# A change to a kernel

A Trainium2 kernel in raw Bass. Each change is traced through the code before it is run; then its result is given, and at the end why.

## The inputs

From the reference program:

~~~python
D_MODEL = 1024
BATCH = 1
SEQ = 1024
DEPTH = 1
DEC_BATCH = 8
DEC_SEQ = 1
PAST_LEN = 8192
PAGE_SIZE = 128
MIX_WIDTH = D_MODEL
SSM_WIDTH = MIX_WIDTH // 2
CONV_WIDTH = MIX_WIDTH - SSM_WIDTH
SSM_GROUP = 16
N_SSM_GROUPS = SSM_WIDTH // SSM_GROUP
SSM_STATE = 64
CONV_K = 3
CONV_HEADS = 8
D_FF = 2816
IN_PROJ_WIDTH = SSM_WIDTH + 3 * CONV_WIDTH
EPS = 1e-6
DT_MIN = 1e-3
DT_MAX = 1e-1
kernel_name = "hymba_s5_shortconv_macaron_step"
~~~

The reference program's inputs, by name, type and shape:

~~~text
x_prompt: float32 [1, 1024, 1024]
x_sample: float32 [8, 1, 1024]
state_ssm_re: float32 [1, 8, 32, 64]
state_ssm_im: float32 [1, 8, 32, 64]
state_conv: float32 [1, 8, 2, 512]
ffn1_norm: float32 [1, 1024]
ffn1_w_gate: float32 [1, 1024, 2816]
ffn1_w_up: float32 [1, 1024, 2816]
ffn1_w_down: float32 [1, 2816, 1024]
mix_norm: float32 [1, 1024]
w_in: float32 [1, 1024, 2048]
ssm_lambda_re: float32 [1, 32, 64]
ssm_lambda_im: float32 [1, 32, 64]
ssm_log_dt: float32 [1, 32]
ssm_b_re: float32 [1, 32, 64, 16]
ssm_b_im: float32 [1, 32, 64, 16]
ssm_c_re: float32 [1, 32, 16, 64]
ssm_c_im: float32 [1, 32, 16, 64]
ssm_d: float32 [1, 512]
ssm_w_glu: float32 [1, 512, 512]
ssm_b_glu: float32 [1, 512]
conv_w: float32 [1, 3, 512]
w_out: float32 [1, 1024, 1024]
ffn2_norm: float32 [1, 1024]
ffn2_w_gate: float32 [1, 1024, 2816]
ffn2_w_up: float32 [1, 1024, 2816]
ffn2_w_down: float32 [1, 2816, 1024]
final_norm: float32 [1024]
~~~

## The kernel

This version passes the check below. Parts that the changes do not touch are left out, as marked.

~~~python
from contextlib import ExitStack
import numpy as np
import concourse.bass as bass
from concourse import mybir
F32 = mybir.dt.float32
F32R = mybir.dt.float32r
ALU = mybir.AluOpType
ACT = mybir.ActivationFunctionType
P = 128
D = 1024
DC = D // P
SEQ = 1024
DEC = 8
S8 = 8
NK = SEQ // S8
NT = SEQ + DEC
TB = 3
TW = NT // TB
QW = TW // 4
XN = TB * DC
FF = 2816
NF = FF // P
W = 512
WC = W // P
# ... lines 25 to 31 left out
YC = DEC + NK
# ... lines 33 to 37 left out
class Unit:
    def __init__(self, slot, before):
        self.slot, self.before = slot, before
    def full(self, bank):
        return 3 * self.before + bank + 1
    def at(self, step):
# ... lines 44 to 62 stand in the diff
    add("buffer", 1)
# ... lines 64 to 71 left out
    for j in range(4):
        add(("y", j), j % 2)
    add("states", 0)
# ... lines 75 to 87 stand in the diff
WEIGHTED += [("glu", j) for j in range(WC)]
# ... lines 89 to 94 stand in the diff
def hybrid_trunk(nc, a, o):
    ctx = ExitStack()
    def sb(name, shape, dt=F32, stack=ctx):
        return stack.enter_context(nc.sbuf_tensor(name, shape, dt))
    def sem(name):
        return ctx.enter_context(nc.semaphore(name))
    def dram(name, shape):
        return nc.dram_tensor(name, shape, F32, kind="Internal").ap()
    with ctx:
        HT = sb("HT", [P, DC, NT])
        RAW = sb("RAW", [P, 3, D])
        WH = sb("WH", [P, 3, D], F32R)
        WL = sb("WL", [P, 3, D], F32R)
        IDENT = sb("IDENT", [P, P])
        ONES = sb("ONES", [P, P])
        S = sb("S", [P, NT])
        T = sb("T", [P, NT])
        GAIN = sb("GAIN", [P, 3, DC])
        EPSC = sb("EPSC", [P, 1])
# ... lines 114 to 119 left out
        RQ = sb("RQ", [QW, 2 * TB, 4])
# ... lines 121 to 131 left out
        HH = sb("HH", [P, 2, NT], F32R)
        HL = sb("HL", [P, 2, NT], F32R)
# ... lines 134 to 139 left out
        R = sb("R", [P, NT])
# ... lines 141 to 157 left out
        XH = sb("XH", [P, DC, NT], F32R)
        XL = sb("XL", [P, DC, NT], F32R)
# ... lines 160 to 186 left out
        AB = [[ctx.enter_context(nc.psum_tensor(f"bank{s}{b}", [P, 512], F32)) for b in range(3)] for s in range(2)]
        DB = [ctx.enter_context(nc.psum_tensor(f"bank_down{b}", [P, 512], F32)) for b in range(2)]
        UD = dram("u_scratch", [W, NT])
# ... lines 190 to 192 left out
        banks_full = [sem("banks_full_0"), sem("banks_full_1")]
        banks_free = [sem("banks_free_0"), sem("banks_free_1")]
        raw_full = [sem(f"raw_full_{s}") for s in range(3)]
        w_hi = [sem(f"w_hi_{s}") for s in range(3)]
        w_split = [sem(f"w_split_{s}") for s in range(3)]
# ... lines 198 to 202 left out
        x_in = [sem(f"x_in_{s}") for s in range(S8 + 1)]
# ... lines 204 to 207 left out
        diag_x = sem("diag_x")
        xt_full = sem("xt_full")
        xt_free = sem("xt_free")
# ... lines 211 to 217 stand in the diff
        sums_done = sem("sums_done")
        rt_done = sem("rt_done")
# ... lines 220 to 225 stand in the diff
        b_in = sem("b_in")
# ... lines 227 to 259 left out
        def cols(tb):
# ... lines 261 to 267 stand in the diff
        x_rows = a["x_prompt"].rearrange("b (k s) d -> (b k) s d", s=S8)
        xs_rows = a["x_sample"].rearrange("b t d -> (b t) d")
        w_in = a["w_in"][0]
        def columns(w, n, k=DC):
            return w.rearrange("(c p) m -> p c m", p=P)[:, 0:k, n * P:(n + 1) * P] if isinstance(n, int) \
                else w.rearrange("(c p) m -> p c m", p=P)[:, 0:k, bass.ds(n * P, P)]
        def weights_of(name):
            what, j = name
            if what == "glu":
                return columns(a["ssm_w_glu"][0], j, WC)
            first = {"u": 0, "xc": W, "gb": 2 * W, "gc": 3 * W}[what] // P
            return columns(w_in, first + j)
        def down_rows(w, f):
            return w[f * P:(f + 1) * P, :] if isinstance(f, int) else w[bass.ds(f * P, P), :]
        @block.sync
        def _(sp):
# ... lines 284 to 314 stand in the diff
            def store_u(j):
                unit = UNITS[("u", j)]
                sp.wait_ge(banks_free[unit.slot], unit.full(2))
# ... lines 318 to 336 left out
            ug = UD.rearrange("(g c) n -> c g n", c=C16)
# ... lines 338 to 368 left out
            sp.wait_ge(banks_full[unit.slot], unit.full(2))
# ... lines 370 to 378 left out
            sp.dma_start(o["conv_prompt"][0, 0], VO[DEC:DEC + 2, :]).then_inc(small_out, 16)
# ... lines 380 to 388 stand in the diff
            sp.dma_start(GF[:, :], a["final_norm"].rearrange("(o d) -> o d", o=1).to_broadcast([P, D])).then_inc(gf_in, 16)
            y_rows = o["y_prompt"].rearrange("b (k s) d -> (b k) s d", s=S8)
            for s in range(S8 + 1):
# ... lines 392 to 399 left out
        def _(pe):
            def product3(out, wh, wl, xh, xl, first, last):
                pe.matmul(out, wh, xh, start=first, stop=False)
                pe.matmul(out, wh, xl, start=False, stop=False)
                return pe.matmul(out, wl, xh, start=False, stop=last)
            def bank_wait(unit, b):
                if isinstance(unit.before, int) and unit.before == 0:
# ... lines 407 to 412 stand in the diff
                else:
# ... lines 414 to 429 stand in the diff
                    if x_wait is not None:
                        pe.wait_ge(*x_wait[tb])
                    bank_wait(unit, tb)
                    if down is not None:
                        pe.wait_ge(h_ready, 3 * down[0] + tb + 1)
# ... lines 435 to 486 stand in the diff
                    step(i * 2 + 1, 0)
                    step(i * 2 + 2, 1)
                step(NF - 1, 0)
            pe.wait_ge(const_done, 3)
            def x_transpose(s):
                pe.wait_ge(x_in[s], 16)
                for h in range(2):
                    if s > 0:
                        pe.wait_ge(xt_free, 2 * s + h - 1)
                    for c in range(4 * h, 4 * h + 4):
# ... lines 497 to 499 left out
                        else:
# ... lines 501 to 512 stand in the diff
                for s in spreads:
                    x_spread(s)
            def parameters():
                pe.wait_ge(par_set, 3)
                pe.wait_ge(xt_free, 2 * (S8 + 1))
# ... lines 518 to 527 left out
            x_next((3,), (2,))
# ... lines 529 to 537 stand in the diff
                bank_wait(unit, b)
# ... lines 539 to 541 left out
                last.then_inc(banks_full[unit.slot], 1)
            for n in range(8, 12):
                unit, b = UNITS[("tab", n // 3)], n % 3
                bank_wait(unit, b)
# ... lines 546 to 604 left out
            last.then_inc(banks_full[unit.slot], 3)
# ... lines 606 to 610 left out
            for j in range(WC):
                project(UNITS[("glu", j)], WEIGHTS[("glu", j)], ZH, ZL, WC, x_wait=zw if j == 0 else None)
                if j >= 1:
# ... lines 614 to 620 stand in the diff
            for tb in range(TB):
                down_block(d, d % 2, tb)
            for s in range(S8 + 1):
                unit = UNITS[("out", s)]
                bank_wait(unit, 2)
                last_col = (s + 1) * NK if s < S8 else NT
                pe.wait_ge(down_free, TILES * d + DC * -(-last_col // TW))
# ... lines 628 to 631 left out
                last.then_inc(banks_full[unit.slot], 3)
        @block.scalar
        def _(act):
# ... lines 635 to 641 stand in the diff
            def h_hi(d, par, tb, wait):
# ... lines 643 to 645 left out
                act.activation(HH[:, par, cols(tb)], T[:, cols(tb)], ACT.Copy).then_inc(hi_done, 1)
            def upper(k, i):
# ... lines 648 to 654 stand in the diff
                        act.wait_ge(down_free, TILES * d + DC * tb + c + 1)
                        if i >= 3:
                            block, q = divmod(i - 3, DC)
                            act.wait_ge(acc_done, (DC - 1) * (TB * (k - 1) + block) + max(q, 1))
                        act.activation(SQ[:, (i % 3) * TW:(i % 3 + 1) * TW], HT[:, c, cols(tb)], ACT.Square
                                       ).then_inc(sq_done, 1)
# ... lines 661 to 672 stand in the diff
                squares(0, 0, DC)
                squares(1, 0, 5)
# ... lines 675 to 704 stand in the diff
                        h_hi(f + down, par, tb, (banks_free[1], uu.at(f).full(tb)))
                def step(f, par):
                    split_hi(1, f + wu, unit=uu.at(f - 1))
                    if isinstance(f, int) and f == 1:
# ... lines 709 to 719 stand in the diff
# ... lines 720 to 730 left out
# ... lines 731 to 741 stand in the diff
# ... lines 742 to 744 left out
                act.activation(JUNK[0:m, :], src, ACT.Square, accum_out=SS[0:m, s, 0:1]).then_inc(sq_x, 1)
                act.wait_ge(sq_x, s + 1)
# ... lines 747 to 756 stand in the diff
            split_hi(0, 0)
# ... lines 758 to 763 stand in the diff
# ... lines 764 to 770 left out
            for s in range(6, S8 + 1):
# ... lines 772 to 804 stand in the diff
                act.wait_ge(banks_full[unit.slot], unit.full(b))
                take(act, unit, b)
                if n < 8:
                    act.activation(WT[:, 2 * n:2 * n + 2, :, :].rearrange("p g r n -> p (g r n)"), AB[unit.slot][b][:, :],
                                   ACT.Copy).then_inc(banks_free[unit.slot], 1)
                else:
                    if n == 8:
                        act.wait_ge(disc_p, 5)
                    src = AB[unit.slot][b][0:32, :].rearrange("p (g n) -> p g n", n=P)
# ... lines 814 to 828 left out
            for c in range(WC):
# ... lines 830 to 842 left out
                if c == 0:
                    for n, items in enumerate(V_BANKS):
# ... lines 845 to 847 left out
                        src = AB[vu.slot][b][:, 0:len(items) * YC].rearrange("p (q n) -> p q n", n=YC)
# ... lines 849 to 887 left out
            for j in range(WC):
                unit = UNITS[("glu", j)]
                for tb in range(TB):
                    act.wait_ge(banks_full[unit.slot], unit.full(tb))
# ... lines 892 to 894 left out
                    act.activation(S[:, cols(tb)], AB[unit.slot][tb][:, 0:TW], ACT.Sigmoid, bias=BG[:, j:j + 1]
                                   ).then_inc(banks_free[unit.slot], 1)
                for tb in range(TB):
# ... lines 898 to 911 stand in the diff
                m = NK if s < S8 else DEC
                act.wait_ge(banks_full[unit.slot], unit.full(2))
# ... lines 914 to 922 left out
        def _(dve):
            def f(t):
                return t.bitcast(F32)
            def split_lo(slot, n, k=DC):
                dve.wait_ge(w_hi[slot], n + 1)
                dve.tensor_tensor(WL[:, slot, 0:k * P], RAW[:, slot, 0:k * P], f(WH[:, slot, 0:k * P]), ALU.subtract
                                  ).then_inc(w_split[slot], 1)
            def h_lo(d, par, tb):
                dve.wait_ge(hi_done, 3 * d + tb + 1)
                dve.tensor_tensor(HL[:, par, cols(tb)], T[:, cols(tb)], f(HH[:, par, cols(tb)]), ALU.subtract
                                  ).then_inc(h_ready, 1)
# ... lines 934 to 941 left out
            def add_block(d, tb, scale=0.5):
                for j in range(DC):
                    add_tile(d, tb, j, scale)
# ... lines 945 to 954 stand in the diff
                    dve.reciprocal(RQ[:, n, :], RQ[:, n, :]).then_inc(rcp_done, 1)
                    dve.wait_ge(rcp_done, n + 1)
                    for q in range(4):
                        at = tb * TW + q * QW
                        dve.tensor_scalar(R[0:QW, at:at + QW], IDENT[0:QW, 0:QW], RQ[:, n, q:q + 1], None, ALU.mult
                                          ).then_inc(diag_done, 1)
                for tb in range(TB):
                    for j in range(DC):
                        add_tile(d, tb, j, scale)
                        if tb > 0 and j == 5:
# ... lines 965 to 978 stand in the diff
                    dve.wait_ge(banks_full[1], uu.at(n).full(tb))
                    dve.wait_ge(banks_free[0], ug.at(n).full(tb))
# ... lines 981 to 987 stand in the diff
                    split_lo(1, n + wu)
                    split_lo(2, n + (down - 1))
                    for tb in range(TB):
                        add_block(n + (down - 1), tb)
                        mul(n, tb)
                        if tb == 0:
# ... lines 994 to 1001 stand in the diff
# ... lines 1002 to 1012 left out
                split_lo(1, n + wu)
                split_lo(2, n + down - 1)
# ... lines 1015 to 1025 stand in the diff
                    last = dve.tensor_copy(LRI[:, n, :], DB[0][:, 32 * n:32 * n + GP])
# ... lines 1027 to 1029 left out
                for ri in range(2):
                    dve.wait_ge(par_full, 2 + ri)
                    for g2 in range(2):
                        half = slice(g2 * NS, (g2 + 1) * NS)
                        src = DB[1 - ri][half, :].rearrange("p (g e c) -> p g e c", e=2, c=C16)[:, :, g2, :]
                        dve.tensor_scalar(CA[half, :, ri, 0:C16], src, (1.0, -1.0)[ri], None, ALU.mult).then_inc(c_done, 1)
# ... lines 1036 to 1038 left out
            def x_tile(s):
# ... lines 1040 to 1047 left out
                dve.tensor_scalar(R[0:m, s * P:s * P + m], IDENT[0:m, 0:m], RS[0:m, s:s + 1], None, ALU.mult
                                  ).then_inc(diag_x, 1)
# ... lines 1050 to 1065 stand in the diff
            x_scaled(1, 5)
# ... lines 1067 to 1078 stand in the diff
                    split_lo(2, DOWNC)
            unit = UNITS[("tab", 3)]
            dve.wait_ge(banks_free[unit.slot], unit.full(2))
# ... lines 1082 to 1152 left out
            for j in range(WC):
                unit = UNITS[("glu", j)]
                for tb in range(TB):
                    dve.wait_ge(banks_free[unit.slot], unit.full(tb))
                    dve.wait_ge(h_ready, 3 * (DOWNS + j - 1) + tb + 1)
# ... lines 1158 to 1161 left out
                if j < 2:
                    next_lo(("glu", j + 2))
# ... lines 1164 to 1176 stand in the diff
            for s in range(S8 + 1):
# ... lines 1178 to 1181 left out
                dve.tensor_tensor(SS[0:m, s, 0:1], SS[0:m, s, 0:1], SS[0:m, s, 1:2], ALU.add).then_inc(ss_sum, 1)
# ... lines 1183 to 1194 left out
        def _(pool):
# ... lines 1196 to 1203 left out
            pool.memset(ONES[:, :], 1.0).then_inc(const_done, 1)
            pool.memset(EPSC[:, :], EPS).then_inc(const_done, 1)
# ... lines 1206 to 1212 left out
                           ).then_inc(par_in, 16)
# ... lines 1214 to 1224 stand in the diff
                        i, n = DC * tb + c, TB * (k - 1) + tb
                        pool.wait_ge(sq_done, XN * (k - 1) + i + 1)
                        square = lambda j: SQ[:, (j % 3) * TW:(j % 3 + 1) * TW]
                        if c == 1:
                            ins = pool.tensor_tensor(R[:, cols(tb)], square(i - 1), square(i), ALU.add)
                        else:
                            pool.wait_ge(acc_done, (DC - 1) * n + c - 1)
                            ins = pool.tensor_tensor(R[:, cols(tb)], R[:, cols(tb)], square(i), ALU.add)
                        ins.then_inc(acc_done, 1)
                lower(k, 0, XN)
# ... lines 1235 to 1238 left out
            for ri, name in enumerate(("ssm_c_re", "ssm_c_im")):
                src = a[name][0].rearrange("(q g) c p -> (g c) q p", q=4)
# ... lines 1241 to 1415 left out
    for name, shape in _OUTS:
# ... lines 1417 to 1420 left out
~~~

## The check

Each version is built for the chip and then run in the instruction-level simulator with its race detector on. The run must end, and the outputs must be finite and agree with the reference within bounds. A version can fail by a data race, a semaphore race, a deadlock, NaN or inf, wrong values, a read of memory that it has not written, or a refusal by the build. The simulator fills memory that was never written with NaN and refuses most reads of bytes that still belong to an earlier tile. The race detector takes semaphore waits and drains, with what follows from them, as order. Queue order serves between TensorE's matmuls and transposes, except in the row-tile case below; on another engine it does not order a compute instruction's write after an earlier compute instruction's read, whatever the distance. It also counts as data races, when nothing orders them, two engines on one PSUM bank and 32-partition quadrant, reads included; two matmuls from different row tiles of one tiling mode into one bank and quadrant; and two Pool instructions in which different Q7 cores both read or both write the same 16 partitions, the cores being counted from each operand's start partition. A wait on an engine's compute instruction covers its earlier compute instructions. Most reads of SBUF or PSUM bytes last written under another tensor's name are refused, padding included.

## Change 1, to the kernel above

~~~diff
--- before.py
+++ after.py
@@ -44,19 +44,22 @@
         return Unit(self.slot, self.before + step)
 def plan():
     units, used, weights, loaded = {}, [0, 0], {}, [0, 0, 0]
-    def add(name, slot, weighted=False, times=1):
+    def weigh(name, slot, times=1):
+        weights[name] = (slot, loaded[slot])
+        loaded[slot] += times
+    def add(name, slot, weighted=False, times=1, weights_in=None):
         units[name] = Unit(slot, used[slot])
         used[slot] += times
         if weighted:
-            weights[name] = loaded[slot]
-            loaded[slot] += times
-    for n in range(3):
-        add(("rms", n), 1)
+            weigh(name, slot if weights_in is None else weights_in, times)
     add("gate1", 0, True, NF)
     add("up1", 1, True, NF)
-    add("norm2", 1)
-    for j in range(WC):
-        add(("u", j), j % 2, True)
+    weigh("down1", 2, NF - 1)
+    weigh("last1", 0)
+    for j, slot in enumerate((2, 1, 0, 1)):
+        add(("u", j), j % 2, True, weights_in=slot)
+    weigh("downc", 2, WC)
+    weigh("downs", 2, WC - 1)
     for n in range(4):
         add(("tab", n), n % 2)
     add("carried", 0)
@@ -75,13 +78,21 @@
     add("vout", 1)
     for j in range(WC):
         add(("glu", j), j % 2, True)
-    add("norm3", 1)
+    weigh("last_s", 1)
+    weigh("up2_first", 2)
+    weigh("down2", 2, NF - 1)
     add("gate2", 0, True, NF)
-    add("up2", 1, True, NF)
+    add("up2", 1)
+    weigh("up2_rest", 1, NF - 1)
+    used[1] += NF - 1
+    weigh("last2", 0)
     for s in range(S8 + 1):
         add(("out", s), s % 2)
     return units, weights
 UNITS, WEIGHTS = plan()
+FIRST_UP = {"1": WEIGHTS["up1"], "2": WEIGHTS["up2_first"]}
+UP = {"1": WEIGHTS["up1"][1], "2": WEIGHTS["up2_rest"][1] - 1}
+GATE = {"1": WEIGHTS["gate1"][1], "2": WEIGHTS["gate2"][1]}
 WEIGHTED = [("u", j) for j in range(WC)]
 for _c in range(WC):
     WEIGHTED += [("xc", _c), ("gc", _c), ("gb", _c)]
@@ -89,6 +100,9 @@
 DOWN1, DOWNC, DOWNS, DOWN2 = 0, NF, NF + WC, NF + 2 * WC
 ND = 2 * NF + 2 * WC
 TILES = TB * DC
+def down_weights(d):
+    special = {NF - 1: "last1", DOWNS + WC - 1: "last_s", ND - 1: "last2"}
+    return WEIGHTS[special[d]] if isinstance(d, int) and d in special else (2, d)
 V_ITEMS = 2 * GP
 V_BANKS = [list(range(b, min(b + 3, V_ITEMS))) for b in range(0, V_ITEMS, 3)]
 Y_BANKS = [[0, 1, 2], [3, 4, 5], [6, 7]]
@@ -211,7 +225,7 @@
         par_full = sem("par_full")
         par_free = sem("par_free")
         xn_hi = sem("xn_hi")
-        xn_ready = sem("xn_ready")
+        xn_low = [sem("xn_low_pool"), sem("xn_low_dve")]
         xn_tmp = sem("xn_tmp")
         sq_done = sem("sq_done")
         acc_done = sem("acc_done")
@@ -220,6 +234,8 @@
         rcp_done = sem("rcp_done")
         diag_done = sem("diag_done")
         const_done = sem("const_done")
+        spread_full = sem("spread_full")
+        spread_free = sem("spread_free")
         gain_in = sem("gain_in")
         consts_in = sem("consts_in")
         c_in = sem("c_in")
@@ -261,7 +277,22 @@
             return slice(tb * TW, (tb + 1) * TW)
         def ring(i):
             return (S, T)[i % 6 // 3][:, (i % 3) * TW:(i % 3 + 1) * TW]
+        def x_bank(s):
+            if s < 6:
+                return AB[1][1 + s % 2], s - 2 if s >= 2 else None
+            return AB[1][2], s - 1
+        def by_dve(i):
+            return i % 3 == 2
+        def low_count(k, i):
+            if by_dve(i):
+                return xn_low[1], XN // 3 * k + (i + 1) // 3
+            return xn_low[0], XN // 3 * 2 * k + (i + 1) - (i + 1) // 3
+        def wait_xn(eng, k):
+            eng.wait_ge(*low_count(k, XN - 2))
+            eng.wait_ge(*low_count(k, XN - 1))
         def take(eng, unit, bank=0):
+            if isinstance(unit.before, int) and 3 * unit.before + bank == 0:
+                return
             eng.wait_ge(banks_free[unit.slot], 3 * unit.before + bank)
         def last_tile(d):
             return TILES * (d + 1)
@@ -284,31 +315,35 @@
             def load(slot, n, src):
                 if not (isinstance(n, int) and n == 0):
                     sp.wait_ge(w_split[slot], n)
-                k = src.shape[1] if slot < 2 else DC
-                dst = RAW[:, slot, 0:k * P]
-                if slot < 2:
-                    dst = dst.rearrange("p (c m) -> p c m", m=P)
+                dst = RAW[:, slot, :]
+                if len(src.shape) == 3:
+                    dst = dst.rearrange("p (c m) -> p c m", m=P)[:, 0:src.shape[1]]
                 sp.dma_start(dst, src).then_inc(raw_full[slot], 16)
             def load_named(name):
-                load(UNITS[name].slot, WEIGHTS[name], weights_of(name))
+                load(*WEIGHTS[name], weights_of(name))
             for s in range(2):
                 sp.dma_start(X[:, s, :], x_rows[:, s, :]).then_inc(x_in[s], 16)
             load(0, 0, columns(a["ffn1_w_gate"][0], 0))
             for s in range(2, S8):
                 sp.dma_start(X[:, s, :], x_rows[:, s, :]).then_inc(x_in[s], 16)
+                if s == 3:
+                    load(1, 0, columns(a["ffn1_w_up"][0], 0))
             sp.dma_start(XD[:, :], xs_rows).then_inc(x_in[S8], 16)
-            load(1, 0, columns(a["ffn1_w_up"][0], 0))
             sp.dma_start(o["conv_sample"][0, :, 0, :], a["state_conv"][0, :, 1, :]).then_inc(small_out, 16)
             load(2, 0, down_rows(a["ffn1_w_down"][0], 0))
             def ffn_rest(which, wg, wu, wd, down):
-                with sp.Fori(1, NF) as f:
-                    load(0, f + WEIGHTS["gate" + which], columns(wg, f))
-                    load(1, f + WEIGHTS["up" + which], columns(wu, f))
+                with sp.Fori(1, NF - 1) as f:
+                    load(0, f + GATE[which], columns(wg, f))
+                    load(1, f + UP[which], columns(wu, f))
                     load(2, f + down, down_rows(wd, f))
+                f = NF - 1
+                load(0, f + GATE[which], columns(wg, f))
+                load(1, f + UP[which], columns(wu, f))
+                load(*WEIGHTS["last" + which], down_rows(wd, f))
             ffn_rest("1", a["ffn1_w_gate"][0], a["ffn1_w_up"][0], a["ffn1_w_down"][0], DOWN1)
             for j in range(2):
                 load_named(("u", j))
-            sp.wait_ge(xn_ready, 2 * XN)
+            wait_xn(sp, 1)
             for ri, name in enumerate(("state_ssm_re", "state_ssm_im")):
                 sp.dma_start(CARR[:, ri, :], a[name][0].rearrange("b (g e) p -> (b g) (e p)", e=2)).then_inc(carr_in, 16)
             sp.dma_start(CBUF[:, :], a["state_conv"][0].rearrange("b r c -> (b r) c")).then_inc(carr_in, 16)
@@ -380,9 +415,9 @@
             for j in range(2, WC):
                 load_named(("glu", j))
                 load(2, DOWNS + j - 1, down_rows(a["w_out"][0], j - 1))
-            load(0, WEIGHTS["gate2"], columns(a["ffn2_w_gate"][0], 0))
-            load(2, DOWNS + 3, down_rows(a["w_out"][0], 3))
-            load(1, WEIGHTS["up2"], columns(a["ffn2_w_up"][0], 0))
+            load(*WEIGHTS["gate2"], columns(a["ffn2_w_gate"][0], 0))
+            load(*WEIGHTS["last_s"], down_rows(a["w_out"][0], 3))
+            load(*WEIGHTS["up2_first"], columns(a["ffn2_w_up"][0], 0))
             load(2, DOWN2, down_rows(a["ffn2_w_down"][0], 0))
             ffn_rest("2", a["ffn2_w_gate"][0], a["ffn2_w_up"][0], a["ffn2_w_down"][0], DOWN2)
             sp.wait_ge(small_out, 16 * 7)
@@ -407,6 +442,7 @@
                     return
                 pe.wait_ge(banks_free[unit.slot], 3 * unit.before + b - 2)
             def down_tile(d, par, tb, j):
+                slot = down_weights(d)[0]
                 tile = TILES * d + DC * tb + j
                 if isinstance(d, int) and d == 0 and tb == 0 and j < 2:
                     pe.wait_ge(par_free, 3)
@@ -414,16 +450,18 @@
                     pe.wait_ge(down_free, tile - 1)
                 out = DB[(DC * tb + j) % 2][:, 0:TW]
                 m = slice(j * P, (j + 1) * P)
-                product3(out, WH[:, 2, m], WL[:, 2, m], HH[:, par, cols(tb)], HL[:, par, cols(tb)], True, True
+                product3(out, WH[:, slot, m], WL[:, slot, m], HH[:, par, cols(tb)], HL[:, par, cols(tb)], True, True
                          ).then_inc(down_full, 1)
             def down_start(d):
-                pe.wait_ge(w_split[2], d + 1)
+                slot, n = down_weights(d)
+                pe.wait_ge(w_split[slot], n + 1)
             def down_block(d, par, tb):
                 pe.wait_ge(h_ready, 3 * d + tb + 1)
                 for j in range(DC):
                     down_tile(d, par, tb, j)
-            def project(unit, weight, xh=XH, xl=XL, k=DC, x_wait=None, xn=None, down=None, after={}):
-                pe.wait_ge(w_split[unit.slot], weight + 1)
+            def project(unit, weight, xh=XH, xl=XL, k=DC, x_wait=None, down=None):
+                slot, number = weight
+                pe.wait_ge(w_split[slot], number + 1)
                 if down is not None:
                     down_start(down[0])
                 for tb in range(TB):
@@ -435,52 +473,65 @@
                     out = AB[unit.slot][tb][:, 0:TW]
                     for c in range(k):
                         m = slice(c * P, (c + 1) * P)
-                        if xn is not None:
-                            pe.wait_ge(xn_ready, XN * xn + DC * tb + c + 1)
-                        last = product3(out, WH[:, unit.slot, m], WL[:, unit.slot, m], xh[:, c, cols(tb)],
+                        last = product3(out, WH[:, slot, m], WL[:, slot, m], xh[:, c, cols(tb)],
                                         xl[:, c, cols(tb)], c == 0, c == k - 1)
                         if c == k - 1:
                             last.then_inc(banks_full[unit.slot], 1)
                         if down is not None:
                             down_tile(down[0], down[1], tb, c)
-                        if (tb, c) in after:
-                            after[tb, c]()
-            def norm_sums(unit, k, tb):
-                bank_wait(unit, tb)
+            def project_two(units, weights, k, after):
+                for slot, number in weights:
+                    pe.wait_ge(w_split[slot], number + 1)
+                for tb in range(TB):
+                    for unit in units:
+                        bank_wait(unit, tb)
+                    for group in (((0, 1),) if tb < TB - 1 else ((0,), (1,))):
+                        for c in range(DC):
+                            m = slice(c * P, (c + 1) * P)
+                            if group[0] == 0:
+                                pe.wait_ge(*low_count(k, DC * tb + c))
+                            for n in group:
+                                slot = weights[n][0]
+                                last = product3(AB[units[n].slot][tb][:, 0:TW], WH[:, slot, m], WL[:, slot, m],
+                                                XH[:, c, cols(tb)], XL[:, c, cols(tb)], c == 0, c == DC - 1)
+                                if c == DC - 1:
+                                    last.then_inc(banks_full[units[n].slot], 1)
+                            if (tb, c) in after:
+                                after[tb, c]()
+            def norm_sums(free, k, tb):
+                pe.wait_ge(banks_free[free.slot], free.full(tb))
                 pe.wait_ge(acc_done, (DC - 1) * (TB * (k - 1) + tb + 1))
                 for q in range(4):
                     at = tb * TW + q * QW
-                    last = pe.matmul(AB[unit.slot][tb][0:QW, TW + q:TW + q + 1], R[:, at:at + QW], ONES[:, 0:1],
+                    last = pe.matmul(AB[1][tb][0:QW, TW + q:TW + q + 1], R[:, at:at + QW], ONES[:, 0:1],
                                      start=True, stop=True)
                 last.then_inc(sums_done, 1)
-            def norm_spread(unit, k, tb):
+            def norm_spread(k, tb):
                 for q in range(4):
                     at = tb * TW + q * QW
                     pe.wait_ge(diag_done, 4 * (TB * (k - 1) + tb) + q + 1)
-                    last = pe.matmul(AB[unit.slot][tb][:, q * QW:(q + 1) * QW], ONES[0:QW, :], R[0:QW, at:at + QW],
+                    last = pe.matmul(AB[1][tb][:, q * QW:(q + 1) * QW], ONES[0:QW, :], R[0:QW, at:at + QW],
                                      start=True, stop=True)
-                last.then_inc(banks_full[unit.slot], 1)
-            def last_down(d, unit, k):
+                last.then_inc(spread_full, 1)
+            def last_down(d, free, k):
                 down_start(d)
                 for tb in range(TB):
                     pe.wait_ge(h_ready, 3 * d + tb + 1)
                     for j in range(DC):
                         down_tile(d, d % 2, tb, j)
                         if tb > 0 and j == 4:
-                            norm_sums(unit, k, tb - 1)
+                            norm_sums(free, k, tb - 1)
                         if tb > 0 and j == DC - 1:
-                            norm_spread(unit, k, tb - 1)
-                return {(0, 3): lambda: norm_sums(unit, k, TB - 1), (1, 0): lambda: norm_spread(unit, k, TB - 1)}
-            def ffn(which, down, xn, after, between):
+                            norm_spread(k, tb - 1)
+                return {(0, 3): lambda: norm_sums(free, k, TB - 1), (1, 0): lambda: norm_spread(k, TB - 1)}
+            def ffn(which, down, k, after, between):
                 ug, uu = UNITS["gate" + which], UNITS["up" + which]
-                wg, wu = WEIGHTS["gate" + which], WEIGHTS["up" + which]
-                project(ug, wg, xn=xn, after=after)
-                project(uu, wu)
+                project_two((ug, uu), (WEIGHTS["gate" + which], FIRST_UP[which]), k, after)
                 if between is not None:
                     between()
                 def step(f, par):
-                    project(ug.at(f), f + wg)
-                    project(uu.at(f), f + wu, down=(f + (down - 1), par))
+                    project(ug.at(f), (0, f + GATE[which]))
+                    project(uu.at(f), (1, f + UP[which]), down=(f + (down - 1), par))
                 step(1, 0)
                 step(2, 1)
                 with pe.Fori(1, (NF - 2) // 2) as i:
@@ -501,12 +552,13 @@
                             last = pe.transpose(DB[h][:, (c % 4) * DEC:(c % 4 + 1) * DEC], XD[:, m], IDENT[0:DEC, 0:DEC])
                     last.then_inc(xt_full, 1)
             def x_spread(s):
-                unit, b = UNITS[("rms", s // 3)], s % 3
                 m = P if s < S8 else DEC
-                bank_wait(unit, b)
+                bank, earlier = x_bank(s)
+                if earlier is not None:
+                    pe.wait_ge(spread_free, earlier + 1)
                 pe.wait_ge(diag_x, s + 1)
-                pe.matmul(AB[unit.slot][b][:, 0:m], ONES[0:m, :], R[0:m, s * P:s * P + m], start=True, stop=True
-                          ).then_inc(banks_full[unit.slot], 1)
+                pe.matmul(bank[:, 0:m], ONES[0:m, :], R[0:m, s * P:s * P + m], start=True, stop=True
+                          ).then_inc(spread_full, 1)
             def x_next(transposes, spreads):
                 for s in transposes:
                     x_transpose(s)
@@ -529,9 +581,10 @@
             x_next((4,), (3,))
             ffn("1", DOWN1, 0, {(0, DC - 1): lambda: x_next((5, 6), (4, 5)), (1, DC - 1): lambda: x_next((7, 8), (6, 7, 8))},
                 parameters)
-            after = last_down(DOWN1 + NF - 1, UNITS["norm2"], 1)
-            for j in range(WC):
-                project(UNITS[("u", j)], WEIGHTS[("u", j)], xn=1 if j == 0 else None, after=after if j == 0 else {})
+            after = last_down(DOWN1 + NF - 1, UNITS["up1"].at(NF - 1), 1)
+            project_two((UNITS[("u", 0)], UNITS[("u", 1)]), (WEIGHTS[("u", 0)], WEIGHTS[("u", 1)]), 1, after)
+            for j in range(2, WC):
+                project(UNITS[("u", j)], WEIGHTS[("u", j)])
             pe.wait_ge(disc_p, 4)
             for n in range(8):
                 unit, b = UNITS[("tab", n // 3)], n % 3
@@ -614,7 +667,7 @@
                     down_start(DOWNS + j - 1)
                     for tb in range(TB):
                         down_block(DOWNS + j - 1, (j - 1) % 2, tb)
-            after = last_down(DOWNS + 3, UNITS["norm3"], 2)
+            after = last_down(DOWNS + 3, UNITS[("glu", 3)], 2)
             ffn("2", DOWN2, 2, after, None)
             d = DOWN2 + NF - 1
             down_start(d)
@@ -635,7 +688,7 @@
             def split_hi(slot, n, k=DC, unit=None, down=None):
                 act.wait_ge(raw_full[slot], (n + 1) * 16)
                 if unit is not None:
-                    act.wait_ge(banks_full[slot], unit.full(2))
+                    act.wait_ge(banks_full[unit.slot], unit.full(2))
                 if down is not None:
                     act.wait_ge(down_full, last_tile(down))
                 act.activation(WH[:, slot, 0:k * P], RAW[:, slot, 0:k * P], ACT.Copy).then_inc(w_hi[slot], 1)
@@ -648,7 +701,10 @@
                 tb, c = divmod(i, DC)
                 act.wait_ge(xn_tmp, XN * k + i + 1)
                 act.activation(XH[:, c, cols(tb)], ring(i), ACT.Copy).then_inc(xn_hi, 1)
-            def norm(unit, k, d, free_unit):
+            def spread(n, columns, src):
+                act.wait_ge(spread_full, n + 1)
+                act.activation(R[:, columns], src, ACT.Copy).then_inc(spread_free, 1)
+            def norm(k, d, free_unit):
                 def squares(tb, first, last):
                     for c in range(first, last):
                         i = DC * tb + c
@@ -661,12 +717,10 @@
                 def root(tb):
                     n = TB * (k - 1) + tb
                     act.wait_ge(sums_done, n + 1)
-                    act.activation(RQ[:, n, :], AB[unit.slot][tb][0:QW, TW:TW + 4], ACT.Sqrt, bias=EPSC[0:QW, :],
+                    act.activation(RQ[:, n, :], AB[1][tb][0:QW, TW:TW + 4], ACT.Sqrt, bias=EPSC[0:QW, :],
                                    scale=1.0 / D).then_inc(rt_done, 1)
-                def spread(tb):
-                    act.wait_ge(banks_full[unit.slot], unit.full(tb))
-                    take(act, unit, tb)
-                    act.activation(R[:, cols(tb)], AB[unit.slot][tb][:, 0:TW], ACT.Copy).then_inc(banks_free[unit.slot], 1)
+                def spread_block(tb):
+                    spread(S8 + 1 + TB * (k - 1) + tb, cols(tb), AB[1][tb][:, 0:TW])
                 def uppers(first, last):
                     for i in range(first, last):
                         upper(k, i)
@@ -675,30 +729,29 @@
                 root(0)
                 squares(1, 5, DC)
                 squares(2, 0, 1)
-                spread(0)
+                spread_block(0)
                 squares(2, 1, 5)
                 root(1)
                 squares(2, 5, DC)
-                spread(1)
+                spread_block(1)
                 for u in free_unit:
                     act.wait_ge(banks_full[u.slot], u.full(2))
                 uppers(0, 6)
                 root(2)
                 uppers(6, DC + 3)
-                spread(2)
+                spread_block(2)
                 uppers(DC + 3, XN)
-            def ffn(which, down, last_next):
+            def ffn(which, down):
                 ug, uu = UNITS["gate" + which], UNITS["up" + which]
-                wg, wu = WEIGHTS["gate" + which], WEIGHTS["up" + which]
-                def silu(f, d):
-                    if isinstance(f, int) and f == 0:
-                        take(act, ug)
-                    for tb in range(TB):
+                wg, wu = GATE[which], UP[which]
+                def silu(f, blocks=range(TB)):
+                    for tb in blocks:
                         act.wait_ge(banks_full[0], ug.at(f).full(tb))
                         if not (isinstance(f, int) and f == 0):
                             act.wait_ge(banks_free[1], uu.at(f - 1).full(tb))
                         else:
-                            act.wait_ge(xn_ready, XN if down == 0 else 3 * XN)
+                            take(act, ug, tb)
+                            wait_xn(act, 0 if down == 0 else 2)
                         act.activation(S[:, cols(tb)], AB[0][tb][:, 0:TW], ACT.Silu).then_inc(banks_free[0], 1)
                 def uppers(f, par):
                     for tb in range(TB):
@@ -709,11 +762,12 @@
                         split_hi(2, down) if down == 0 else split_hi(2, down, down=down - 1)
                     else:
                         split_hi(2, f + (down - 1), down=f + (down - 2))
-                    silu(f, f + down)
+                    silu(f)
                     split_hi(0, f + (wg + 1), unit=ug.at(f))
                     uppers(f, par)
-                silu(0, down)
+                silu(0, (0, 1))
                 split_hi(0, wg + 1, unit=ug)
+                silu(0, (2,))
                 uppers(0, 0)
                 if down == 0:
                     act.wait_ge(lri_done, 3)
@@ -731,11 +785,9 @@
                 f = NF - 1
                 split_hi(1, f + wu, unit=uu.at(f - 1))
                 split_hi(2, f + (down - 1), down=f + (down - 2))
-                silu(f, f + down)
-                if last_next is not None:
-                    split_hi(0, last_next, unit=ug.at(f))
+                silu(f)
+                split_hi(0, WEIGHTS["last" + which][1], unit=ug.at(f))
                 uppers(f, 1)
-                split_hi(2, f + down, down=f + down - 1)
             act.wait_ge(const_done, 3)
             def x_rms(s):
                 src, m = (X[:, s, :], P) if s < S8 else (XD[:, :], DEC)
@@ -747,10 +799,8 @@
                 act.activation(RS[0:m, s:s + 1], SS[0:m, s, 0:1], ACT.Sqrt, bias=EPSC[0:m, :], scale=1.0 / D
                                ).then_inc(sqrt_x, 1)
             def x_spread(s):
-                unit, b = UNITS[("rms", s // 3)], s % 3
                 m = P if s < S8 else DEC
-                act.wait_ge(banks_full[unit.slot], unit.full(b))
-                act.activation(R[:, s * P:s * P + m], AB[unit.slot][b][:, 0:m], ACT.Copy).then_inc(banks_free[unit.slot], 1)
+                spread(s, slice(s * P, s * P + m), x_bank(s)[0][:, 0:m])
             x_rms(0)
             x_rms(1)
             x_spread(0)
@@ -758,6 +808,7 @@
             for s in range(2, 5):
                 x_rms(s)
                 x_spread(s - 1)
+            split_hi(1, 0)
             for i in range(DC):
                 upper(0, i)
             x_rms(5)
@@ -772,33 +823,35 @@
                 x_spread(s)
             for i in range(2 * DC, XN):
                 upper(0, i)
-            split_hi(1, 0)
-            ffn("1", DOWN1, WEIGHTS[("u", 0)])
-            split_hi(1, WEIGHTS[("u", 1)], unit=UNITS["up1"].at(NF - 1))
+            ffn("1", DOWN1)
+            split_hi(*WEIGHTS[("u", 0)], down=DOWN1 + NF - 2)
+            split_hi(*WEIGHTS[("u", 1)], unit=UNITS["up1"].at(NF - 1))
             act.wait_ge(disc_p, 4)
-            norm(UNITS["norm2"], 1, NF - 1, [UNITS["gate1"].at(NF - 1), UNITS["up1"].at(NF - 1)])
+            norm(1, NF - 1, [UNITS["gate1"].at(NF - 1), UNITS["up1"].at(NF - 1)])
             def evict(unit, tb, dst):
                 act.wait_ge(banks_full[unit.slot], unit.full(tb))
                 take(act, unit, tb)
                 act.activation(dst[:, cols(tb)], AB[unit.slot][tb][:, 0:TW], ACT.Copy).then_inc(banks_free[unit.slot], 1)
             def next_split(name):
                 i = WEIGHTED.index(name)
-                slot = UNITS[name].slot
-                before = [w for w in WEIGHTED[:i] if UNITS[w].slot == slot]
+                slot, number = WEIGHTS[name]
+                before = [w for w in WEIGHTED[:i] if WEIGHTS[w][0] == slot]
                 k = WC if name[0] == "glu" else DC
-                split_hi(slot, WEIGHTS[name], k, unit=UNITS[before[-1]])
+                split_hi(slot, number, k, unit=UNITS[before[-1]])
             for j in range(WC):
                 unit = UNITS[("u", j)]
                 dst = (S, T)[j % 2]
                 if j >= 2:
                     act.wait_ge(u_out[j - 2], 16)
                 if j == 0:
-                    act.wait_ge(xn_ready, 2 * XN)
+                    split_hi(*WEIGHTS[("u", 2)], down=DOWN1 + NF - 1)
+                    wait_xn(act, 1)
                 for tb in range(TB):
                     evict(unit, tb, dst)
-                next_split(WEIGHTED[j + 2])
                 if j == 0:
-                    split_hi(2, DOWNC, down=DOWNC - 1)
+                    split_hi(2, DOWNC, unit=unit)
+                else:
+                    next_split(WEIGHTED[j + 2])
             act.wait_ge(down_full, last_tile(DOWN1 + NF - 1))
             for n in range(12):
                 unit, b = UNITS[("tab", n // 3)], n % 3
@@ -898,14 +951,14 @@
                     h_hi(DOWNS + j, j % 2, tb, (gate_done, 3 * j + tb + 1))
                 if j < 2:
                     next_split(("glu", j + 2))
+                if j == 3:
+                    split_hi(*WEIGHTS["last_s"], unit=UNITS[("glu", 3)])
                 if j >= 1:
                     split_hi(2, DOWNS + j, down=DOWNS + j - 1)
                 if j == 2:
-                    split_hi(0, WEIGHTS["gate2"], unit=UNITS[("glu", 2)])
-                if j == 3:
-                    split_hi(1, WEIGHTS["up2"], unit=UNITS[("glu", 3)])
-            norm(UNITS["norm3"], 2, DOWNS + 3, [UNITS[("glu", 3)]])
-            ffn("2", DOWN2, None)
+                    split_hi(*WEIGHTS["gate2"], unit=UNITS[("glu", 2)])
+            norm(2, DOWNS + 3, [UNITS[("glu", 3)]])
+            ffn("2", DOWN2)
             act.wait_ge(h_ready, 3 * ND)
             for s in range(S8 + 1):
                 unit = UNITS[("out", s)]
@@ -945,10 +998,21 @@
             def scaled(k, i):
                 tb, c = divmod(i, DC)
                 if i >= 6:
-                    dve.wait_ge(xn_ready, XN * k + i - 5)
+                    dve.wait_ge(*low_count(k, i - 6))
                 dve.scalar_tensor_tensor(ring(i), HT[:, c, cols(tb)], GAIN[:, k, c:c + 1], R[:, cols(tb)], ALU.mult,
                                          ALU.mult).then_inc(xn_tmp, 1)
-            def norm(unit, k, d, scale):
+            def lower(k, i):
+                tb, c = divmod(i, DC)
+                dve.wait_ge(xn_hi, XN * k + i + 1)
+                dve.tensor_tensor(XL[:, c, cols(tb)], ring(i), f(XH[:, c, cols(tb)]), ALU.subtract
+                                  ).then_inc(xn_low[1], 1)
+            def normalised(k, tb):
+                for i in range(DC * tb, DC * (tb + 1) + 2):
+                    if i < DC * (tb + 1):
+                        scaled(k, i)
+                    if i - 2 >= DC * tb and by_dve(i - 2):
+                        lower(k, i - 2)
+            def norm(k, d, scale):
                 def diagonals(tb):
                     n = TB * (k - 1) + tb
                     dve.wait_ge(rt_done, n + 1)
@@ -965,14 +1029,13 @@
                             diagonals(tb - 1)
                 dve.wait_ge(h_ready, 3 * d + 3)
                 for tb in range(TB):
-                    dve.wait_ge(banks_free[unit.slot], unit.full(tb))
-                    for c in range(DC):
-                        scaled(k, DC * tb + c)
+                    dve.wait_ge(spread_free, S8 + 1 + TB * (k - 1) + tb + 1)
+                    normalised(k, tb)
                     if tb == 0:
                         diagonals(2)
-            def ffn(which, down, last_next):
+            def ffn(which, down):
                 ug, uu = UNITS["gate" + which], UNITS["up" + which]
-                wg, wu = WEIGHTS["gate" + which], WEIGHTS["up" + which]
+                wg, wu = GATE[which], UP[which]
                 def mul(n, tb):
                     if isinstance(n, int) and n == 0:
                         take(dve, uu, tb)
@@ -981,7 +1044,7 @@
                     if not (isinstance(n, int) and n == 0):
                         dve.wait_ge(h_ready, 3 * (n + (down - 1)) + tb + 1)
                     else:
-                        dve.wait_ge(xn_ready, XN if down == 0 else 3 * XN)
+                        wait_xn(dve, 0 if down == 0 else 2)
                     dve.tensor_tensor(T[:, cols(tb)], AB[1][tb][:, 0:TW], S[:, cols(tb)], ALU.mult
                                       ).then_inc(banks_free[1], 1)
                 def step(n, par):
@@ -994,8 +1057,9 @@
                             split_lo(0, n + (wg + 1))
                     for tb in range(TB):
                         h_lo(n + down, par, tb)
-                split_lo(0, wg + 1)
-                for tb in range(TB):
+                for tb in range(TB):
+                    if tb == 2:
+                        split_lo(0, wg + 1)
                     mul(0, tb)
                 for tb in range(TB):
                     h_lo(down, 0, tb)
@@ -1015,11 +1079,11 @@
                 for tb in range(TB):
                     add_block(n + down - 1, tb)
                     mul(n, tb)
-                    if tb == 0 and last_next is not None:
-                        split_lo(0, last_next)
-                for tb in range(TB):
-                    h_lo(n + down, 1, tb)
-                split_lo(2, n + down)
+                    if tb == 0:
+                        split_lo(*WEIGHTS["last" + which])
+                    else:
+                        h_lo(n + down, 1, tb - 1)
+                h_lo(n + down, 1, TB - 1)
             def parameters():
                 dve.wait_ge(par_full, 1)
                 for n in range(3):
@@ -1050,16 +1114,15 @@
             def x_scaled(tb, last_tile):
                 if tb == 0:
                     dve.wait_ge(gain_in, 48)
-                unit = UNITS[("rms", last_tile // 3)]
-                dve.wait_ge(banks_free[unit.slot], unit.full(last_tile % 3))
+                dve.wait_ge(spread_free, last_tile + 1)
                 dve.wait_ge(xt_free, 2 * last_tile + 2)
-                for c in range(DC):
-                    scaled(0, DC * tb + c)
+                normalised(0, tb)
             x_tile(0)
             x_tile(1)
             split_lo(0, 0)
             for s in range(2, 5):
                 x_tile(s)
+            split_lo(1, 0)
             x_scaled(0, 2)
             x_tile(5)
             x_tile(6)
@@ -1067,12 +1130,12 @@
             x_tile(7)
             x_tile(8)
             x_scaled(2, 8)
-            split_lo(1, 0)
-            ffn("1", DOWN1, WEIGHTS[("u", 0)])
-            split_lo(1, WEIGHTS[("u", 1)])
-            norm(UNITS["norm2"], 1, DOWN1 + NF - 1, 0.5)
+            ffn("1", DOWN1)
+            split_lo(*WEIGHTS[("u", 0)])
+            split_lo(*WEIGHTS[("u", 1)])
+            norm(1, DOWN1 + NF - 1, 0.5)
             def next_lo(name):
-                split_lo(UNITS[name].slot, WEIGHTS[name], WC if name[0] == "glu" else DC)
+                split_lo(*WEIGHTS[name], WC if name[0] == "glu" else DC)
             for j in range(WC):
                 next_lo(WEIGHTED[j + 2])
                 if j == 0:
@@ -1164,13 +1227,13 @@
                 if j >= 1:
                     for tb in range(TB):
                         add_block(DOWNS + j - 1, tb, 1.0)
+                        if tb == 0 and j == 3:
+                            split_lo(*WEIGHTS["last_s"])
                     split_lo(2, DOWNS + j)
                 if j == 2:
-                    split_lo(0, WEIGHTS["gate2"])
-                if j == 3:
-                    split_lo(1, WEIGHTS["up2"])
-            norm(UNITS["norm3"], 2, DOWNS + 3, 1.0)
-            ffn("2", DOWN2, None)
+                    split_lo(*WEIGHTS["gate2"])
+            norm(2, DOWNS + 3, 1.0)
+            ffn("2", DOWN2)
             for tb in range(TB):
                 add_block(DOWN2 + NF - 1, tb)
             dve.wait_ge(gf_in, 16)
@@ -1214,11 +1277,13 @@
             pool.dma_start(TMP[64:64 + GP, 0, 0:2], a["ssm_log_dt"][0].rearrange("(g e) -> g e", e=2)).then_inc(dt_in, 16)
             def lower(k, first, last):
                 for i in range(first, last):
+                    if by_dve(i):
+                        continue
                     tb, c = divmod(i, DC)
                     pool.wait_ge(xn_hi, XN * k + i + 1)
                     pool.tensor_tensor(XL[:, c, cols(tb)], ring(i), XH[:, c, cols(tb)].bitcast(F32), ALU.subtract
-                                       ).then_inc(xn_ready, 1)
-                pool.wait_ge(xn_ready, XN * k + last)
+                                       ).then_inc(xn_low[0], 1)
+                pool.wait_ge(*low_count(k, last - 1 if not by_dve(last - 1) else last - 2))
             def norm(k):
                 for tb in range(TB):
                     for c in range(1, DC):
~~~

### Trace

1. Diff in order.
- `plan()`: weight numbers become (slot, number); the rms/norm units go. `down_weights` is new.
- Semaphores: `xn_ready` becomes `xn_low[0]` (Pool) and `xn_low[1]` (DVE); `spread_full` and `spread_free` are new.
- Helpers: `x_bank`, `by_dve`, `low_count`, `wait_xn`; `take` returns at count 0.
- SP: up weights load earlier; last down rows go to slot 0 or 1.
- PE: `project_two` interleaves two units; norm and rms spreads use AB[1].
- ACT: `spread`, split `silu(0)`, new split order.
- DVE: does every third `lower`; `split_lo` and `h_lo` move.
- Pool: `lower` skips the DVE items.

2. Weight numbers.
- Slot 0: gate1 0..21, last1 22, u2 23.
- Slot 1: up1 0..21, u1 22, u3 23.
- Slot 2: down1 0..20, u0 21, downc 22..25, downs 26..28, up2_first 29, down2 30..50.
- DOWNC=22, DOWNS=26 and DOWN2=30, so the plain `(2, d)` agrees. The specials are d=21, 29 and 51.
- `UP["2"]` is the first up2_rest number minus 1, so f=1 gives that first number. The numbering is consistent.

3. Can last1 overwrite a gate in use? `split_hi(0, WEIGHTS["last" + which][1], unit=ug.at(f))` waits for gate 21's third bank, and `split_lo` waits for `w_hi`. SP's load 22 waits for `w_split[0]>=22`, meaning gate 21 is split. PE waits for 23. u0 in slot 2 waits for down 20, the last reader there. u2 in slot 0 waits for `down=DOWN1+NF-1`, the reader of last1. Closed.

4. Slot 2 in the second FFN: `split_hi(2, down, down=down-1)` at f=1 waits only for down 29, yet up2_first in slot 2 is read later by the up projection. Is that overwritten early? ACT first runs `split_hi(1, f + wu, unit=uu.at(f - 1))`, which waits for `uu.full(2)`, the end of that projection. Closed by that line.
Who splits number 29? At j=3 `split_hi(2, DOWNS + j, down=DOWNS + j - 1)` gives 29 after down 28, and DVE's `split_lo(2, DOWNS + j)` matches. ACT issues last_s before 29. DVE asks for last_s after its first add block, while down 28 still needs DVE adds. ACT's last_s waits only for glu3 and its raw load, so no cycle forms.

5. u order. ACT: u2, evict u0, DOWNC, evict u1, u3. DVE: u2, then DOWNC, then u3. DOWNC waits for u0's `full(2)`, which is the slot 2 reader. u2's split now precedes the eviction that `store_u(0)` awaits. If SP stored u0 before loading u2, a cycle would result; those SP lines (318 to 336) are left out. RAW slot 0 is free once last1 is split, so nothing printed forces that order. It stays a residual risk.

6. `low_count`. For k=0 Pool items 0,1,3,4 give 1,2,3,4-1... For i=4 the formula is 5-1=4 and for i=3 it is 4-1=3, so the sequence is 1,2,3,4. DVE items 2,5,23 give 1,2,8. The strides per k are 16 and 8. Items 22 (Pool, 16) and 23 (DVE, 8) are each engine's last, so `wait_xn` covers all 24. Each semaphore has one producing engine. Closed.

7. Ring reuse: scaled(6) waits for item 0 (Pool), and scaled(8) waits for item 2 (`xn_low[1]>=1`). The DVE item's own read is thus waited for, not left to queue order. `normalised` issues scaled(i), then lower(i-2). In tb 0 lower(5) comes after scaled(7) and needs upper(5). ACT's `uppers(0, 6)` supplies it before `root(2)`. Then diagonals(2) needs root(2), which needs PE's sums at (0,3), and PE needs only items 0..3. PE's (1,0) spread needs item 8: DVE lowers it after scaled(10), and `uppers(6, DC + 3)` covers 6..10. The final `spread_block(2)` then proceeds. No deadlock.

8. x-phase banks. s=0,2,4 use AB[1][1]; s=1,3,5,6,7,8 use AB[1][2]. s=2 waits for `spread_free>=1`, s=5 for 4, s=6 for 6, s=8 for 8. Each covers the previous reader of its bank.
up1 now has before=0, so does its tb=1 matmul into AB[1][1] race with ACT's read of spread 4? PE first waits for `low_count(0, 8)`. That item follows DVE's `spread_free>=6`. tb=2 waits for item 16, which follows `spread_free>=9`. Closed transitively.

9. Norm banks. `norm_sums` waits for up1.at(21) or glu3 to be freed at tb. `norm_spread` overwrites the bank only after diag_done, which follows ACT's root read. u1's `bank_wait` does not cover ACT's spread read, but item 8*tb does, through `spread_free` >= 10, 11, 12 for k=1. At tb=2, group (0,) performs that wait before group (1,). Sums and spread of block 2 happen at (0,3) and (1,0), before AB[1][2] is used. Different banks hold the interleaved groups, so one `start` does not clear the other's bits, as the Trainium skill's PSUM page describes the zero region. Closed.

10. XL overwritten by DVE for k=1 while PE reads the old copy? DVE waits for `xn_hi`, and ACT's upper follows banks_full of gate1 and up1 at 21. For k=2, glu3 follows every earlier projection on PE. The operands have the form `h_lo` already uses: F32 minus a bitcast F32R, into F32R. Closed.

11. Split `silu(0)`: blocks 0 and 1, then gate 1's split waiting for `ug.full(2)`, then block 2. DVE mirrors it: mul 0, mul 1, split_lo, mul 2. `wait_xn` protects S and T before their overwrite. `take` with before=0, bank=1 waits for the same engine's prior increment. In the last step, `h_lo(21, tb-1)` after mul(tb) waits for ACT's h_hi, which waits for silu, last1's split and mul(tb-1). No cycle.

12. Early up weights: DVE's `split_lo(1, 0)` waits for ACT, which first finishes spread 3. PE needs transpose 4 and diagonal 3, both served by DVE's tiles up to 4 beforehand. Closed. Pool's final wait in `lower` no longer covers DVE items; the following Pool code is partly left out. The printed norm writes R only behind sq_done, ordered after DVE's adds.

13. Weighing: no printed fault remains. The riskiest access is PE writing AB[1][tb] after ACT's spread read, closed by `pe.wait_ge(*low_count(k, DC * tb + c))` with DVE's `spread_free` wait. Left-out SP order and Pool lines are the residue. The forecast is a pass.

Verdict before the run: it passes the check (chance of passing: 80 in 100).

### Result

The version passed the check.

## Why change 1 passed

A near version failed with a data race:

~~~text
PsumBankConflict: PSUM bank conflict (core 0): PE WRITE(bank12) and the earlier Activation READ(bank12) both use PSUM bank 5, partitions 0-31, and nothing orders them: the earlier instruction is Activation instruction #5 and engine PE is only synchronized with Activation instructions through #4.
Prior Instruction I-6485 : ACT Activation wait:S[spread_full]>=1 out=[dt.float32@R_set:[[1032, 128], [1, 128]]] in=[dt.float32@bank12_set:[[512, 128], [1, 128]], 0, 1, 0] func=ActivationFunctionType.Copy  update:S[spread_free]++1
[cut]
~~~

From that version to this one (the hunks that bear on the fault; 5 others are left out):

~~~diff
--- before.py
+++ after.py
@@ -278,4 +278,8 @@
         def ring(i):
             return (S, T)[i % 6 // 3][:, (i % 3) * TW:(i % 3 + 1) * TW]
+        def x_bank(s):
+            if s < 6:
+                return AB[1][1 + s % 2], s - 2 if s >= 2 else None
+            return AB[1][2], s - 1
         def by_dve(i):
             return i % 3 == 2
@@ -549,9 +554,9 @@
             def x_spread(s):
                 m = P if s < S8 else DEC
-                at = s % 4 * P
-                if s >= 4:
-                    pe.wait_ge(spread_free, s - 3)
+                bank, earlier = x_bank(s)
+                if earlier is not None:
+                    pe.wait_ge(spread_free, earlier + 1)
                 pe.wait_ge(diag_x, s + 1)
-                pe.matmul(AB[1][2][:, at:at + m], ONES[0:m, :], R[0:m, s * P:s * P + m], start=True, stop=True
+                pe.matmul(bank[:, 0:m], ONES[0:m, :], R[0:m, s * P:s * P + m], start=True, stop=True
                           ).then_inc(spread_full, 1)
             def x_next(transposes, spreads):
@@ -796,6 +801,5 @@
             def x_spread(s):
                 m = P if s < S8 else DEC
-                at = s % 4 * P
-                spread(s, slice(s * P, s * P + m), AB[1][2][:, at:at + m])
+                spread(s, slice(s * P, s * P + m), x_bank(s)[0][:, 0:m])
             x_rms(0)
             x_rms(1)
~~~

The easiest place to break is the run of RMS spreads. PE writes a broadcast into a slot 1 bank while ACT may still be copying the previous one out.

In the near version every spread used `AB[1][2]`. Each took up to 128 columns at `at = s % 4 * P`, and PE waited only `if s >= 4`, with `pe.wait_ge(spread_free, s - 3)`. That protects columns, not the bank. The message names ACT's read of bank12 behind `spread_full>=1`, which is spread 0. The PE write is likely spread 1, at columns 128 to 255. PE was ordered only through Activation #4, and the read is #5.

The deciding rule is in the check and in the PSUM skill page: two engines may not be on one bank and 32-partition quadrant unordered, even at disjoint columns.

Now `x_bank` puts spreads 0, 2 and 4 in `AB[1][1]` and spreads 1, 3, 5, 6, 7 and 8 in `AB[1][2]`. `pe.wait_ge(spread_free, earlier + 1)` waits for the last reader of the same bank: 1 for s=2, 2 for s=3, 3 for s=4, 4 for s=5, and 6, 7 and 8 for s=6, 7 and 8. Spreads 0 and 1 need no wait because their banks differ.

The first up projection reuses both banks. Items 8 and 16, awaited through `low_count`, follow `spread_free` 6 and 9.

The trace in hindsight. The forecast was right. Step 8 decided it: it assigned the spreads to banks, matched waits 1, 4, 6 and 8 to earlier readers, and closed the up projection through items 8 and 16.

Step 6 has one false count, "give 1,2,3,4-1...": items 0, 1, 3 and 4 give 1, 2, 3 and 4, as the same step then states.

Step 5 left the SP order in the omitted lines open, and step 12 left part of the Pool code open. The pass settles both for the simulator; a chip run is not run. Step 13 named a neighbouring access, the projection after ACT's spread read, as the riskiest. The near failure was between two spreads, which step 8 covers.

To carry over. When small PE results read by another engine are packed into PSUM, check each write against the last reader of the whole bank and quadrant, not only of the same columns.
